# Reordered expert-weight streaming with one down-projection path, weight transposes moved into the gate-up phase, and router logits scaled after the matmul

A Trainium2 kernel in raw Bass, reviewed for correctness before it was run.

## The reference

~~~python
import jax, jax.numpy as jnp
from jax import lax
import numpy as np
D_MODEL = 1024
BATCH = 1
SEQ = 256
DEPTH = 1
CHUNK = 64
N_META = 16
POOL_WIDTH = 512
POOL_WINDOWS = (2, 4, 8, 16)
POOL_GROUPS = len(POOL_WINDOWS)
POOL_GROUP_DIM = POOL_WIDTH // POOL_GROUPS
POOL_OUT_DIM = D_MODEL // POOL_GROUPS
CONV_WIDTH = 512
CONV_KERNEL = 31
N_BRANCHES = 2
IN_COLS = POOL_WIDTH + 2 * CONV_WIDTH + N_BRANCHES * D_MODEL
N_EXPERTS = 32
TOP_K = 4
D_EXPERT = D_MODEL
SWIGLU_LIMIT = 7.0
SWIGLU_ALPHA = 1.702
MOE_BLOCK = 256
RMS_EPS = 1e-5
LN_EPS = 1e-5
kernel_name = "hybrid_pool_conformerconv_moe_block"
def rmsnorm(x, g):
    xf = x.astype(jnp.float32)
    y = xf * lax.rsqrt(jnp.mean(xf * xf, axis=-1, keepdims=True) + RMS_EPS)
    return (y * g.astype(jnp.float32)).astype(x.dtype)
def pool_mixer(u, w_grp, scale):
    b, l, _ = u.shape
    uf = u.astype(jnp.float32)
    cs = jnp.cumsum(uf, axis=1)
    t = jnp.arange(1, l + 1, dtype=jnp.float32)[None, :, None]
    outs = []
    for g, w in enumerate(POOL_WINDOWS):
        c = cs[..., g * POOL_GROUP_DIM:(g + 1) * POOL_GROUP_DIM]
        c_prev = jnp.pad(c, ((0, 0), (w, 0), (0, 0)))[:, :l]
        mean = (c - c_prev) / jnp.minimum(t, float(w))
        outs.append(mean - uf[..., g * POOL_GROUP_DIM:(g + 1) * POOL_GROUP_DIM])
    d = jnp.stack(outs, axis=2).astype(u.dtype)
    y = jnp.einsum('blgc,gcd->blgd', d, w_grp).reshape(b, l, D_MODEL)
    return y * scale
def conformer_conv(v, gt, k_dw, b_dw, ln_g, ln_b, w_pw2, b_pw2):
    a = v * jax.nn.sigmoid(gt)
    c = lax.conv_general_dilated(
        a, k_dw[:, None, :], window_strides=(1,),
        padding=[(CONV_KERNEL - 1, 0)],
        dimension_numbers=('NWC', 'WIO', 'NWC'),
        feature_group_count=CONV_WIDTH) + b_dw
    cf = c.astype(jnp.float32)
    mu = jnp.mean(cf, axis=-1, keepdims=True)
    var = jnp.mean(jnp.square(cf - mu), axis=-1, keepdims=True)
    cn = ((cf - mu) * lax.rsqrt(var + LN_EPS) * ln_g.astype(jnp.float32)
          + ln_b.astype(jnp.float32)).astype(v.dtype)
    return jax.nn.silu(cn) @ w_pw2 + b_pw2
def moe_ffn(h, router_w, router_b, w_gu, b_gu, w_dn, b_dn):
    n_tok = h.shape[0]
    logits = h.astype(jnp.float32) @ router_w.astype(jnp.float32) + router_b.astype(jnp.float32)
    top_v, top_i = lax.top_k(logits, TOP_K)
    gates = jax.nn.softmax(top_v, axis=-1)
    n_assign = n_tok * TOP_K
    e_flat = top_i.reshape(-1)
    tok_flat = jnp.arange(n_assign, dtype=jnp.int32) // TOP_K
    g_flat = gates.reshape(-1)
    order = jnp.argsort(e_flat)
    se, stok, sg = e_flat[order], tok_flat[order], g_flat[order]
    counts = jnp.bincount(e_flat, length=N_EXPERTS)
    padded = (counts + MOE_BLOCK - 1) // MOE_BLOCK * MOE_BLOCK
    start = jnp.cumsum(counts) - counts
    pend = jnp.cumsum(padded)
    pstart = pend - padded
    dest = pstart[se] + jnp.arange(n_assign, dtype=jnp.int32) - start[se]
    n_blocks = -(-n_assign // MOE_BLOCK) + N_EXPERTS
    n_slots = n_blocks * MOE_BLOCK
    slot_tok = jnp.zeros((n_slots,), jnp.int32).at[dest].set(stok)
    slot_g = jnp.zeros((n_slots,), jnp.float32).at[dest].set(sg)
    block_e = jnp.minimum(
        jnp.searchsorted(pend, jnp.arange(n_blocks, dtype=pend.dtype) * MOE_BLOCK, side='right'),
        N_EXPERTS - 1)
    def expert_block(args):
        idx, gw, e = args
        xb = h[idx]
        gu = xb @ w_gu[e] + b_gu[e]
        gate, up = gu[:, :D_EXPERT], gu[:, D_EXPERT:]
        gate = jnp.minimum(gate, SWIGLU_LIMIT)
        up = jnp.clip(up, -SWIGLU_LIMIT, SWIGLU_LIMIT)
        act = (up + 1.0) * (gate * jax.nn.sigmoid(gate * SWIGLU_ALPHA))
        y = act @ w_dn[e] + b_dn[e]
        return y * gw[:, None].astype(y.dtype)
    y = lax.map(expert_block, (slot_tok.reshape(n_blocks, MOE_BLOCK),
                               slot_g.reshape(n_blocks, MOE_BLOCK), block_e))
    return jax.ops.segment_sum(y.reshape(n_slots, D_MODEL), slot_tok, num_segments=n_tok)
def setup_inputs(seed: int = 0) -> dict:
    key = jax.random.key(seed)
    ks = jax.random.split(key, 24)
    f32 = jnp.float32
    n = lambda k, s, sc: jax.random.normal(k, s, f32) * sc
    L_ = DEPTH
    return {
        "x": n(ks[0], (BATCH, SEQ, D_MODEL), 1.0),
        "meta_tokens": n(ks[1], (N_META, D_MODEL), 1.0),
        "norm_mix_g": 1.0 + n(ks[2], (L_, D_MODEL), 0.05),
        "w_in": n(ks[3], (L_, D_MODEL, IN_COLS), D_MODEL ** -0.5),
        "b_in": n(ks[4], (L_, IN_COLS), 0.02),
        "w_pool_grp": n(ks[5], (L_, POOL_GROUPS, POOL_GROUP_DIM, POOL_OUT_DIM), POOL_GROUP_DIM ** -0.5),
        "pool_scale": 1.0 + n(ks[6], (L_, D_MODEL), 0.1),
        "w_dwconv": n(ks[7], (L_, CONV_KERNEL, CONV_WIDTH), CONV_KERNEL ** -0.5),
        "b_dwconv": n(ks[8], (L_, CONV_WIDTH), 0.02),
        "conv_ln_g": 1.0 + n(ks[9], (L_, CONV_WIDTH), 0.05),
        "conv_ln_b": n(ks[10], (L_, CONV_WIDTH), 0.02),
        "w_pw2": n(ks[11], (L_, CONV_WIDTH, D_MODEL), CONV_WIDTH ** -0.5),
        "b_pw2": n(ks[12], (L_, D_MODEL), 0.02),
        "w_out": n(ks[13], (L_, D_MODEL, D_MODEL), D_MODEL ** -0.5),
        "norm_ffn_g": 1.0 + n(ks[14], (L_, D_MODEL), 0.05),
        "router_w": n(ks[15], (L_, D_MODEL, N_EXPERTS), D_MODEL ** -0.5),
        "router_b": n(ks[16], (L_, N_EXPERTS), 0.01),
        "w_gate_up": n(ks[17], (L_, N_EXPERTS, D_MODEL, 2 * D_EXPERT), D_MODEL ** -0.5),
        "b_gate_up": n(ks[18], (L_, N_EXPERTS, 2 * D_EXPERT), 0.02),
        "w_down": n(ks[19], (L_, N_EXPERTS, D_EXPERT, D_MODEL), D_EXPERT ** -0.5),
        "b_down": n(ks[20], (L_, N_EXPERTS, D_MODEL), 0.02),
        "norm_final_g": 1.0 + n(ks[21], (D_MODEL,), 0.05),
    }
def reference(x, meta_tokens, norm_mix_g, w_in, b_in, w_pool_grp, pool_scale,
              w_dwconv, b_dwconv, conv_ln_g, conv_ln_b, w_pw2, b_pw2, w_out,
              norm_ffn_g, router_w, router_b, w_gate_up, b_gate_up, w_down, b_down,
              norm_final_g):
    bsz, seq, d = x.shape
    meta = jnp.broadcast_to(meta_tokens[None].astype(x.dtype), (bsz, N_META, d))
    h = jnp.concatenate([meta, x], axis=1)
    length = seq + N_META
    c0 = POOL_WIDTH
    c1 = c0 + CONV_WIDTH
    c2 = c1 + CONV_WIDTH
    c3 = c2 + D_MODEL
    for l in range(DEPTH):
        xn = rmsnorm(h, norm_mix_g[l])
        proj = xn @ w_in[l] + b_in[l]
        u = proj[..., :c0]
        v = proj[..., c0:c1]
        gt = proj[..., c1:c2]
        g_a = proj[..., c2:c3]
        g_b = proj[..., c3:]
        y_a = pool_mixer(u, w_pool_grp[l], pool_scale[l])
        y_b = conformer_conv(v, gt, w_dwconv[l], b_dwconv[l], conv_ln_g[l], conv_ln_b[l],
                             w_pw2[l], b_pw2[l])
        mixed = jax.nn.sigmoid(g_a) * y_a + jax.nn.sigmoid(g_b) * y_b
        h = h + mixed @ w_out[l]
        hn = rmsnorm(h, norm_ffn_g[l]).reshape(bsz * length, d)
        h = h + moe_ffn(hn, router_w[l], router_b[l], w_gate_up[l], b_gate_up[l],
                        w_down[l], b_down[l]).reshape(bsz, length, d)
    h = rmsnorm(h, norm_final_g)
    return h[:, N_META:]
_drawn_inputs = setup_inputs
def setup_inputs(seed=0):
    import zlib
    import numpy as np
    out = dict(_drawn_inputs(seed))
    spreads = {}
    factors = {'b_gate_up': 5.768, 'b_down': 6.568}
    for name, (base, spread) in spreads.items():
        noise = np.random.default_rng([zlib.crc32(name.encode()), seed]).standard_normal(out[name].shape)
        drawn = base * np.exp(spread * noise) if base else spread * noise
        out[name] = __import__('jax').numpy.asarray(drawn.astype(out[name].dtype))
    for name, factor in factors.items():
        out[name] = (out[name] * factor).astype(out[name].dtype)
    return out
~~~

## The kernel before

This version passed the check below.

Parts that the change does not touch are left out, as marked.

~~~python
from contextlib import ExitStack
import concourse.bass as bass
from concourse import mybir
ALU = mybir.AluOpType
ACT = mybir.ActivationFunctionType
F32 = mybir.dt.float32
I32 = mybir.dt.int32
U32 = mybir.dt.uint32
AX_X = mybir.AxisListType.X
P = 128
RMS_EPS = 1e-5
LN_EPS = 1e-5
SWIGLU_LIMIT = 7.0
SWIGLU_ALPHA = 1.702
TOP_K = 4
POOL_WINDOWS = (2, 4, 8, 16)
SLOTS = 64
def block_kernel(nc, x, meta_tokens, norm_mix_g, w_in, b_in, w_pool_grp, pool_scale, w_dwconv, b_dwconv,
                 conv_ln_g, conv_ln_b, w_pw2, b_pw2, w_out, norm_ffn_g, router_w, router_b, w_gate_up,
                 b_gate_up, w_down, b_down, norm_final_g, out):
    SEQ, D = x.shape[1], x.shape[2]
    META = meta_tokens.shape[0]
    L = SEQ + META
    CW = w_dwconv.shape[2]
    TAPS = w_dwconv.shape[1]
    E = router_w.shape[2]
    F = w_down.shape[2]
    KC = D // P
    FC = F // P
    CC = CW // P
    TT = SEQ // P
    PAIRS = E // 2
    PAD = TAPS - 1 - META
    LP = L + PAD
    assert (KC, FC, CC, TT, E) == (8, 8, 4, 2, 32) and PAD >= 0
    with ExitStack() as ctx:
        def sb(name, shape, dt=F32):
            return ctx.enter_context(nc.sbuf_tensor(name, shape, dt))
        def sem(name):
            return ctx.enter_context(nc.semaphore(name))
# ... lines 41 to 68 left out
        ps = ctx.enter_context(nc.psum_tensor("ps", [P, 8, 512], F32))
# ... lines 70 to 114 left out
        ON_ACT = ("b_in", "g_mix", "b_dw", "ln_g")
        ON_SP = ("ln_b", "b_pw2", "scale", "g_ffn")
        def col(name, m, k=1):
            o = rows[name][0] + m
            return par[:, 0, o:o + k]
        def tap(k, c):
            return par[:, 1, k * CC + c:k * CC + c + 1]
        def wide(ap, k, w):
            return ap.unsqueeze(2).to_broadcast([P, k, w])
        def bank(b, a, w):
            return ps[:, b, 0:a * w].rearrange("p (a w) -> p a w", w=w)
        BLOCKS = [("v", CW, 12), ("gt", 2 * CW, 14), ("u", 0, 0), ("gA", 3 * CW, 2), ("gA", 3 * CW + 512, 4),
# ... lines 127 to 201 left out
        gu_used = sem("gu_used")
        dn_used = sem("dn_used")
        pick_made = sem("pick_made")
        weigh_made = sem("weigh_made")
        gathered = sem("gathered")
        turned = sem("turned")
        xg_ready = sem("xg_ready")
        spread_ready = sem("spread_ready")
        clamped = sem("clamped")
        sig_ready = sem("sig_ready")
        gated = sem("gated")
        act_ready = sem("act_ready")
        act_turned = sem("act_turned")
        actT_ready = sem("actT_ready")
        y_ready = sem("y_ready")
        scattered = sem("scattered")
        h_added = sem("h_added")
        place_moved = sem("place_moved")
        gfin_in = sem("gfin_in")
        out_ready = sem("out_ready")
        stored = sem("stored")
        NP = 28
        STEPS = PAIRS + 2 * E
        block = ctx.enter_context(nc.Block())
        @block.sync
        def _(sp):
            for t in range(TT):
                sp.dma_start(h[:, t, :], x[0, t * P:(t + 1) * P, :]).then_inc(x_in[t], 16)
            sp.dma_start(meta, meta_tokens).then_inc(meta_in, 16)
            sp.wait_ge(stage_clear, 1)
            for name in ON_SP:
                r0, k, ap = rows[name]
                sp.dma_start(stage[r0:r0 + k, 0, :], ap.rearrange("o (r c) -> (o r) c", c=P)).then_inc(stage_in, 16)
            sp.dma_start(stage[0:TAPS * CC, 1, :], w_dwconv.rearrange("o k (r c) -> (o k r) c", c=P)
                         ).then_inc(stage_in, 16)
            def load_block(i, j, part):
                c0 = BLOCKS[i][1]
# ... lines 239 to 248 left out
            sp.dma_start(rw[:, :, :], router_w[0].rearrange("(k p) e -> p k e", p=P)).then_inc(router_in, 16)
            sp.dma_start(rb[:, :], router_b[0].partition_broadcast(P)).then_inc(router_in, 16)
            sp.dma_start(pw2_sb, w_pw2[0].rearrange("(c p) n -> p c n", p=P)).then_inc(pw2_in, 16)
            sp.wait_ge(proj_done, 8)
            sp.dma_start(wout_sb, w_out[0].rearrange("(c p) n -> p c n", p=P)).then_inc(wout_in, 16)
            def load_gu(e, j):
                k = j % KC
                sp.dma_start(gu_ring[:, j, :], w_gate_up[0, e, k * P:(k + 1) * P, :]).then_inc(gu_in[j], 16)
            def load_dn(e, f):
                sp.dma_start(dn_ring[:, f, :].rearrange("p (j n) -> p j n", j=2),
                             w_down[0, e, 2 * f * P:2 * (f + 1) * P, :].rearrange("(j p) n -> p j n", p=P)
                             ).then_inc(dn_in[f], 16)
            def load_bias(e, i):
                sp.dma_start(bias[0:4, i, :], b_gate_up[0, e, :].rearrange("(r c) -> r c", c=512)
# ... lines 263 to 265 left out
            load_bias(0, 0)
            load_bias(1, 1)
            for j in range(16):
                if j < 10 and j % 2 == 0:
                    sp.wait_ge(proj_done, 12 + 4 * (j // 2))
                if j == 10:
                    sp.wait_ge(pw2_done, 4)
                if j == 12:
                    sp.wait_ge(wout_done, 4)
                load_gu(j // KC, j)
            sp.wait_ge(logits_done, TT)
            sp.wait_ge(place_ready, 1)
            sp.wait_ge(gates_ready, TT)
            for f in range(4):
                load_dn(0, f)
            def load_gu_of(e, i, n):
                for j in range(i * KC, (i + 1) * KC):
                    sp.wait_ge(gu_used, 16 * (n - 1) + j + 1)
                    load_gu(e, j)
                sp.wait_ge(dn_used, 8 * (n - 1) + 4 * i + 1)
                load_bias(e, i)
            def load_dn_of(e, i, n):
                for f in range(4):
                    sp.wait_ge(dn_used, 8 * n + 4 * (i - 1) + f + 1)
                    load_dn(e, f)
            with sp.Fori(1, PAIRS) as n:
                load_gu_of(2 * n, 0, n)
                load_dn_of(2 * n - 1, 1, n - 1)
                load_gu_of(2 * n + 1, 1, n)
                load_dn_of(2 * n, 0, n)
            for f in range(4):
                sp.wait_ge(gu_used, 16 * (PAIRS - 1) + f + 1)
                sp.dma_start(gu_ring[:, f, :].rearrange("p (j n) -> p j n", j=2),
                             w_down[0, E - 1, 2 * f * P:2 * (f + 1) * P, :].rearrange("(j p) n -> p j n", p=P)
                             ).then_inc(gu_in[f], 16)
            sp.wait_ge(flag_ready, 1)
            over = sp.value_load(flag[0:1, 0:1], min_val=0, max_val=1)
            with sp.If(over):
                sp.wait_ge(dn_used, 8 * PAIRS)
                with sp.Fori(0, 2) as r:
                    with sp.Fori(0, E) as e:
                        n = PAIRS + E * r + e
                        load_gu_of(e, 0, n)
                        load_gu_of(e, 1, n)
                        load_dn_of(e, 0, n)
                        load_dn_of(e, 1, n)
                sp.wait_ge(act_ready, 2 * STEPS)
            sp.wait_ge(act_ready, 2 * PAIRS)
            sp.dma_start(gfin, norm_final_g.partition_broadcast(P)).then_inc(gfin_in, 16)
            for t in range(TT):
                sp.wait_ge(out_ready, t + 1)
                sp.dma_start(out[0, t * P:(t + 1) * P, :], outb[:, t, :]).then_inc(stored, 16)
            sp.wait_ge(stored, 16 * TT)
        @block.gpsimd
        def _(pool):
            nc.gpsimd.memset(ident[:], 0.0).then_inc(consts_a, 1)
            nc.gpsimd.memset(ones[:], 1.0).then_inc(consts_a, 1)
            nc.gpsimd.memset(seg[:, :, :], 0.0).then_inc(consts_a, 1)
            pool.wait_ge(consts_a, 1)
            nc.gpsimd.affine_select(out=ident[:], in_=ident[:], compare_op=ALU.not_equal, fill=1.0, base=0,
                                    pattern=[[-1, P]], channel_multiplier=1).then_inc(consts_made, 1)
            pool.wait_ge(consts_a, 3)
# ... lines 328 to 331 left out
            nc.gpsimd.iota(iota[:], pattern=[[1, 2 * SLOTS]], base=0, channel_multiplier=0,
                           allow_small_or_imprecise_dtypes=True).then_inc(consts_made, 1)
            pool.wait_ge(proj_read, 12)
            pool.wait_ge(glu_ready, 4)
            src, dst = uT, sumA
            for lv in range(4):
# ... lines 338 to 343 left out
                nc.gpsimd.tensor_tensor(dst[:, lv - do:CC - do, lo:L], src[:, lv - so:CC - so, lo:L],
                                        src[:, lv - so:CC - so, lo - w:L - w], ALU.add).then_inc(pool_step, 1)
                src, dst = (sumA, sumB) if lv % 2 == 0 else (sumB, sumA)
            pool.wait_ge(pool_step, 4)
            for g, w in enumerate(POOL_WINDOWS):
                s = (sumA[:, g, META:L] if g % 2 == 0 else sumB[:, g - 1, META:L])
                nc.gpsimd.tensor_scalar(s, s, 1.0 / w, None, ALU.mult).then_inc(pool_step, 1)
            for g in range(CC):
                s = (sumA[:, g, META:L] if g % 2 == 0 else sumB[:, g - 1, META:L])
# ... lines 353 to 360 left out
        def _(act):
# ... lines 362 to 368 left out
            for i in range(TT + 1):
                root(i, i + 1, P if i < TT else META)
            def evacuate(n, dst, func, name, m, w=SEQ):
                act.wait_ge(proj_done, n + 1)
                nc.scalar.activation(dst, ps[:, n % 4, 0:w], func, bias=col("b_in", m)).then_inc(proj_read, 1)
            act.wait_ge(par_ready, 1)
            for c in range(CC):
# ... lines 376 to 384 left out
            for m in range(KC):
                act.wait_ge(pool_done, 2 * (m // 2) + 2)
                nc.scalar.activation(mix[:, m, :], ps[:, 4 + m // 2, (m % 2) * SEQ:(m % 2 + 1) * SEQ], ACT.Copy,
                                     scale=col("scale", m)).then_inc(ya_ready, 1)
            for m in range(4, KC):
                act.wait_ge(ya_gated, m - 3)
                evacuate(12 + m, gasig[:, m % 4, :], ACT.Sigmoid, "b_in", 3 * CC + m)
            for m in range(KC):
# ... lines 393 to 400 left out
                if m == 4:
                    act.wait_ge(normed, 1)
                    for c in range(CC):
                        nc.scalar.activation(conv[:, c, :], conv[:, c, :], ACT.Identity, bias=col("ln_b", c),
                                             scale=col("ln_g", c)).then_inc(affine_done, 1)
                    act.wait_ge(affine_done, CC)
                    nc.scalar.activation(cvsig, conv, ACT.Sigmoid).then_inc(cvsig_ready, 1)
            for t in range(TT):
                root(3 + t, TT + 1 + t + 1)
            for t in range(TT):
                act.wait_ge(negmax_ready, t + 1)
                nc.scalar.activation(expl[:, t, :], logits[:, t, :], ACT.Exp, bias=negmax[:, t:t + 1]
                                     ).then_inc(exp_ready, 1)
            def step(n):
                act.wait_ge(turned, n + 1)
                nc.scalar.activation(spread[:, :, :], bank(6, 2, SEQ), ACT.Copy).then_inc(spread_ready, 1)
                for i in range(2):
                    act.wait_ge(clamped, 4 * n + 2 * i + 1)
                    nc.scalar.activation(sig[:, :], work[:, 0, :], ACT.Sigmoid, scale=SWIGLU_ALPHA
                                         ).then_inc(sig_ready, 1)
                    act.wait_ge(act_turned, 2 * n + i + 1)
                    nc.scalar.activation(actT[:, i, :, :], bank(4 + i, FC // 2, P), ACT.Copy).then_inc(actT_ready, 1)
                for i in range(2):
                    act.wait_ge(dn_used, 8 * n + 4 * (i + 1))
                    nc.scalar.activation(acts[:, i, :], ps[:, 6 + i, :], ACT.Copy).then_inc(y_ready, 1)
            with act.Fori(0, PAIRS) as n:
                step(n)
            act.wait_ge(h_added, 4 * PAIRS + 4)
            act.wait_ge(flag_ready, 1)
            over = act.value_load(flag[0:1, 0:1], min_val=0, max_val=1)
            with act.If(over):
                with act.Fori(PAIRS, STEPS) as n:
                    step(n)
                act.wait_ge(h_added, 4 * STEPS + 4)
            for t in range(TT):
                root(5 + t, 2 * TT + 1 + t + 1)
        @block.vector
        def _(dve):
            nc.vector.memset(stage, 0.0).then_inc(stage_clear, 1)
            nc.vector.memset(glu[:, :, 0:PAD], 0.0).then_inc(pads_made, 1)
            def mean(i, k, src, scratch, rows_=P):
                if k > 1:
                    dve.wait_ge(squared, k - 1)
# ... lines 444 to 446 left out
                nc.vector.tensor_scalar(ss[0:rows_, i:i + 1], ss[0:rows_, i:i + 1], 1.0 / D, RMS_EPS, ALU.mult,
                                        ALU.add).then_inc(meaned, 1)
            def invert(i, k, rows_=P):
                dve.wait_ge(rooted, k)
                nc.vector.reciprocal(rstd[0:rows_, i:i + 1], ss[0:rows_, i:i + 1]).then_inc(inverted, 1)
                dve.wait_ge(inverted, k)
            for i in range(TT + 1):
# ... lines 454 to 459 left out
            dve.wait_ge(par_turned, 1)
            nc.vector.tensor_copy(par[:, :, :], bank(2, 2, P)).then_inc(par_ready, 1)
            dve.wait_ge(par_ready, 1)
            for i in range(TT + 1):
                if i < TT:
                    invert(i, i + 1)
                    nc.vector.tensor_scalar(hs[:, i, :], h[:, i, :], rstd[:, i:i + 1], None, ALU.mult
                                            ).then_inc(scaled, 1)
                else:
                    invert(i, i + 1, META)
                    nc.vector.tensor_scalar(meta, meta, rstd[0:META, i:i + 1], None, ALU.mult).then_inc(scaled, 1)
            for q in range(2 * TT):
                t, hf = q // 2, q % 2
                dve.wait_ge(x_turned, q + 1)
                nc.vector.tensor_tensor(xnT[:, 4 * hf:4 * hf + 4, META + t * P:META + (t + 1) * P], bank(4 + q, 4, P),
                                        wide(col("g_mix", 4 * hf, 4), 4, P), ALU.mult).then_inc(xnT_ready, 1)
            dve.wait_ge(x_turned, 2 * TT + 1)
            nc.vector.tensor_tensor(xnT[:, :, 0:META], bank(0, KC, META), wide(col("g_mix", 0, KC), KC, META),
                                    ALU.mult).then_inc(xnT_ready, 1)
            for c in range(CC):
                dve.wait_ge(proj_read, 4 + c + 1)
# ... lines 481 to 495 left out
            nc.vector.scalar_tensor_tensor(conv, ps[:, 4, 0:SEQ].unsqueeze(1).to_broadcast([P, CC, SEQ]), -1.0 / CW,
                                           conv, ALU.mult, ALU.add).then_inc(centred, 1)
            dve.wait_ge(var_summed, 1)
            nc.vector.tensor_scalar(lnr, ps[:, 5, 0:SEQ], 1.0 / CW, LN_EPS, ALU.mult, ALU.add
                                    ).then_inc(var_ready, 1)
            dve.wait_ge(dev_ready, 1)
            nc.vector.reciprocal(lnr, lnr).then_inc(lnr_ready, 1)
            dve.wait_ge(lnr_ready, 1)
            nc.vector.tensor_tensor(conv, conv, lnr.unsqueeze(1).to_broadcast([P, CC, SEQ]), ALU.mult
                                    ).then_inc(normed, 1)
            dve.wait_ge(cvsig_ready, 1)
            nc.vector.tensor_tensor(conv, conv, cvsig, ALU.mult).then_inc(silu_ready, 1)
            dve.wait_ge(proj_read, NP)
            dve.wait_ge(ya_gated, KC)
            for q in range(KC // 2):
                dve.wait_ge(pw2_done, q + 1)
                for m in (2 * q, 2 * q + 1):
                    nc.vector.scalar_tensor_tensor(gbsig[:, m, :], ps[:, 4 + q, (m % 2) * SEQ:(m % 2 + 1) * SEQ],
                                                   col("b_pw2", m), gbsig[:, m, :], ALU.add, ALU.mult
                                                   ).then_inc(yb_gated, 1)
                dve.wait_ge(yb_gated, 2 * q + 2)
                nc.vector.tensor_tensor(mix[:, 2 * q:2 * q + 2, :], mix[:, 2 * q:2 * q + 2, :],
                                        gbsig[:, 2 * q:2 * q + 2, :], ALU.add).then_inc(mix_ready, 1)
            for t in range(TT):
                for hf in range(2):
                    dve.wait_ge(wout_done, 2 * t + hf + 1)
                    nc.vector.tensor_tensor(h[:, t, hf * 512:(hf + 1) * 512], h[:, t, hf * 512:(hf + 1) * 512],
                                            ps[:, 2 * t + hf, :], ALU.add).then_inc(h_added, 1)
                dve.wait_ge(h_added, 2 * t + 2)
                mean(3 + t, TT + 1 + t + 1, h[:, t, :], junk_ffn)
                invert(3 + t, TT + 1 + t + 1)
                nc.vector.tensor_scalar(hs[:, t, :], h[:, t, :], rstd[:, 3 + t:4 + t], None, ALU.mult
                                        ).then_inc(scaled, 1)
            for q in range(2 * TT):
                t, hf = q // 2, q % 2
                dve.wait_ge(hs_turned, q + 1)
                nc.vector.tensor_tensor(hT[:, 4 * hf:4 * hf + 4, t * P:(t + 1) * P], bank(4 + q, 4, P),
                                        wide(col("g_ffn", 4 * hf, 4), 4, P), ALU.mult).then_inc(hT_ready, 1)
            dve.wait_ge(router_in, 32)
            dve.wait_ge(consts_made, 4)
            for t in range(TT):
                dve.wait_ge(logits_done, t + 1)
                nc.vector.tensor_tensor(logits[:, t, :], ps[:, t, 0:E], rb[:, :], ALU.add).then_inc(logits_ready, 1)
            for t in range(TT):
                dve.wait_ge(logits_ready, t + 1)
                nc.vector.max(top[:, t, :], logits[:, t, :]).then_inc(top_ready, 1)
            for t in range(TT):
                dve.wait_ge(top_ready, t + 1)
                nc.vector.max_index(topi[:, t, :], top[:, t, :], logits[:, t, :]).then_inc(topi_ready, 1)
                nc.vector.tensor_scalar(negmax[:, t:t + 1], top[:, t, 0:1], -1.0, None, ALU.mult
                                        ).then_inc(negmax_ready, 1)
            for t in range(TT):
                dve.wait_ge(topi_ready, t + 1)
                nc.vector.tensor_copy(topf[:, t, :], topi[:, t, :]).then_inc(topf_ready, 1)
            for k in range(TOP_K):
                for t in range(TT):
                    if k == 0:
                        dve.wait_ge(topf_ready, t + 1)
                        ins = nc.vector.tensor_scalar(chosen[:, t, 0, :], iota[:, 0:E], topf[:, t, 0:1], None,
                                                      ALU.is_equal)
                    else:
                        dve.wait_ge(chosen_step, TT * (k - 1) + t + 1)
                        ins = nc.vector.scalar_tensor_tensor(chosen[:, t, k, :], iota[:, 0:E], topf[:, t, k:k + 1],
# ... lines 559 to 561 left out
            for t in range(TT):
                dve.wait_ge(exp_ready, t + 1)
                nc.vector.scalar_tensor_tensor(expl[:, t, :], expl[:, t, :], 1.0, chosen[:, t, TOP_K - 1, :],
                                               ALU.mult, ALU.mult, accum_out=esum[:, t:t + 1]).then_inc(esum_ready, 1)
            dve.wait_ge(esum_ready, TT)
            nc.vector.reciprocal(erec[:, :], esum[:, :]).then_inc(erec_ready, 1)
# ... lines 568 to 572 left out
            for t in range(TT):
                nc.vector.scalar_tensor_tensor(place[:, t, 0:E], ps[:, 2, t * E:(t + 1) * E], 1.0,
                                               chosen[:, t, TOP_K - 1, :], ALU.add, ALU.mult).then_inc(place_a, 1)
            nc.vector.reduce_max(most[:, :], ps[0:1, 2, TT * E:(TT + 1) * E], AX_X).then_inc(most_ready, 1)
            dve.wait_ge(place_a, TT)
            nc.vector.tensor_scalar(place[:, :, 0:E], place[:, :, 0:E], -1.0, None, ALU.add).then_inc(place_ready, 1)
            dve.wait_ge(most_ready, 1)
            nc.vector.tensor_scalar(flag[:, :], most[:, :], float(SLOTS), None, ALU.is_gt).then_inc(flag_ready, 1)
            dve.wait_ge(gates_ready, TT)
            dve.wait_ge(place_ready, 1)
            iota_pair = iota[:, 0:SLOTS].unsqueeze(1).unsqueeze(1).to_broadcast([P, TT, 2, SLOTS])
            iota_one = iota[:, :].unsqueeze(1).to_broadcast([P, TT, 2 * SLOTS])
            def select_pair(n, e, first=False):
                if not first:
                    dve.wait_ge(gathered, 2 * n)
# ... lines 588 to 590 left out
                if not first:
                    dve.wait_ge(turned, n)
                dve.wait_ge(pick_made, n + 1)
                for t in range(TT):
                    nc.vector.tensor_tensor(
                        weigh[:, t, :, :, :],
                        pick[:, t, :].rearrange("p (i s) -> p i s", i=2).unsqueeze(2).to_broadcast([P, 2, 2, SLOTS]),
                        gates[:, t, bass.ds(e, 2)].unsqueeze(2).unsqueeze(3).to_broadcast([P, 2, 2, SLOTS]),
                        ALU.mult).then_inc(weigh_made, 1)
            def select_one(n, e):
                dve.wait_ge(gathered, 2 * n)
                nc.vector.tensor_tensor(pick[:, :, :], iota_one,
                                        place[:, :, bass.ds(e, 1)].to_broadcast([P, TT, 2 * SLOTS]),
                                        ALU.is_equal).then_inc(pick_made, 1)
                dve.wait_ge(turned, n)
                dve.wait_ge(pick_made, n + 1)
                for t in range(TT):
                    nc.vector.tensor_tensor(
                        weigh[:, t, :, :, :],
                        pick[:, t, :].rearrange("p (i s) -> p i s", i=2).unsqueeze(2).to_broadcast([P, 2, 2, SLOTS]),
                        gates[:, t, bass.ds(e, 1)].unsqueeze(2).unsqueeze(3).to_broadcast([P, 2, 2, SLOTS]),
                        ALU.mult).then_inc(weigh_made, 1)
            def gather_gain(n):
                for q in range(2):
                    dve.wait_ge(gathered, 2 * n + q + 1)
                    nc.vector.tensor_tensor(xg[:, 4 * q:4 * q + 4, :], bank(4 + q, 4, P),
                                            wide(col("g_ffn", 4 * q, 4), 4, P), ALU.mult).then_inc(xg_ready, 1)
            def swiglu(n, i):
                dve.wait_ge(gu_used, 16 * n + 8 * (i + 1))
                if i:
                    dve.wait_ge(act_ready, 2 * n + i)
# ... lines 622 to 625 left out
                dve.wait_ge(sig_ready, 2 * n + i + 1)
                nc.vector.tensor_tensor(sig[:, :], work[:, 0, :], sig[:, :], ALU.mult).then_inc(gated, 1)
                dve.wait_ge(gated, 2 * n + i + 1)
                dve.wait_ge(clamped, 4 * n + 2 * i + 2)
                nc.vector.scalar_tensor_tensor(acts[:, i, :], work[:, 1, :], 1.0, sig[:, :], ALU.add, ALU.mult
                                               ).then_inc(act_ready, 1)
            def add_outputs(n):
                for q in range(4):
                    t, hf = q // 2, q % 2
                    dve.wait_ge(scattered, 4 * n + q + 1)
                    if q == 0:
                        dve.wait_ge(h_added, 4 * n + 4)
                    nc.vector.tensor_tensor(h[:, t, hf * 512:(hf + 1) * 512], h[:, t, hf * 512:(hf + 1) * 512],
                                            ps[:, q, :], ALU.add).then_inc(h_added, 1)
            select_pair(0, 0, first=True)
            with dve.Fori(0, PAIRS - 1) as n:
# ... lines 642 to 649 left out
            add_outputs(PAIRS - 1)
            dve.wait_ge(h_added, 4 * PAIRS + 4)
            dve.wait_ge(flag_ready, 1)
            over = dve.value_load(flag[0:1, 0:1], min_val=0, max_val=1)
            with dve.If(over):
                for r in range(2):
# ... lines 656 to 658 left out
                    with dve.Fori(0, E) as e:
# ... lines 660 to 664 left out
                        add_outputs(n)
                dve.wait_ge(h_added, 4 * STEPS + 4)
            for t in range(TT):
                mean(5 + t, 2 * TT + 1 + t + 1, h[:, t, :], junk2)
# ... lines 669 to 671 left out
                nc.vector.scalar_tensor_tensor(outb[:, t, :], h[:, t, :], rstd[:, 5 + t:6 + t], gfin,
                                               ALU.mult, ALU.mult).then_inc(out_ready, 1)
        @block.tensor
        def _(pe):
# ... lines 676 to 681 left out
            for q in range(2 * TT):
                pe.wait_ge(scaled, q // 2 + 1)
                for i in range(4):
                    c = 4 * (q % 2) + i
                    ins = nc.tensor.transpose(ps[:, 4 + q, i * P:(i + 1) * P], hs[:, q // 2, c * P:(c + 1) * P],
                                              ident[:])
                ins.then_inc(x_turned, 1)
            pe.wait_ge(scaled, TT + 1)
            for c in range(KC):
                ins = nc.tensor.transpose(ps[:, 0, c * META:(c + 1) * META], meta[:, c * P:(c + 1) * P],
# ... lines 692 to 710 left out
            for m in range(KC):
                g = m // 2
                pe.wait_ge(pooled, g + 1)
                mm(ps[:, 4 + m // 2, (m % 2) * SEQ:(m % 2 + 1) * SEQ], wpool[:, g, (m % 2) * P:(m % 2 + 1) * P],
                   uT[:, g, META:L], start=True, stop=True).then_inc(pool_done, 1)
            for n in range(16, 21):
                project(n)
# ... lines 718 to 733 left out
            for m in range(KC):
                for c in range(CC):
                    ins = mm(ps[:, 4 + m // 2, (m % 2) * SEQ:(m % 2 + 1) * SEQ], pw2_sb[:, c, m * P:(m + 1) * P],
                             conv[:, c, :], start=c == 0, stop=c == CC - 1)
                if m % 2:
                    ins.then_inc(pw2_done, 1)
            pe.wait_ge(wout_in, 16)
            pe.wait_ge(proj_read, NP)
            for t in range(TT):
                for m in range(KC):
                    if t == 0:
                        pe.wait_ge(mix_ready, m // 2 + 1)
                    for hf in range(2):
                        ins = mm(ps[:, 2 * t + hf, :], mix[:, m, t * P:(t + 1) * P],
                                 wout_sb[:, m, hf * 512:(hf + 1) * 512], start=m == 0, stop=m == KC - 1)
                        if m == KC - 1:
                            ins.then_inc(wout_done, 1)
            for q in range(2 * TT):
                pe.wait_ge(scaled, TT + 1 + q // 2 + 1)
                for i in range(4):
                    c = 4 * (q % 2) + i
                    ins = nc.tensor.transpose(ps[:, 4 + q, i * P:(i + 1) * P], hs[:, q // 2, c * P:(c + 1) * P],
                                              ident[:])
                ins.then_inc(hs_turned, 1)
            pe.wait_ge(router_in, 32)
            for t in range(TT):
                pe.wait_ge(hT_ready, 2 * t + 2)
                for k in range(KC):
                    ins = mm(ps[:, t, 0:E], hT[:, k, t * P:(t + 1) * P], rw[:, k, :], start=k == 0, stop=k == KC - 1)
                ins.then_inc(logits_done, 1)
            pe.wait_ge(chosen_step, TT * TOP_K)
            last = [chosen[:, t, TOP_K - 1, :] for t in range(TT)]
            mm(ps[:, 2, 0:E], earlier[:], last[0], start=True, stop=True)
            mm(ps[:, 2, E:2 * E], earlier[:], last[1], start=True, stop=False)
            mm(ps[:, 2, E:2 * E], ones[:], last[0], start=False, stop=True)
            mm(ps[:, 2, 2 * E:3 * E], ones[:], last[0], start=True, stop=False)
            mm(ps[:, 2, 2 * E:3 * E], ones[:], last[1], start=False, stop=True).then_inc(prefix_done, 1)
            def step(n, last=False, over=False):
                pe.wait_ge(pick_made, n + 1)
                for c in range(KC):
                    for t in range(TT):
                        ins = mm(ps[:, 4 + c // 4, (c % 4) * P:(c % 4 + 1) * P], hs[:, t, c * P:(c + 1) * P],
                                 pick[:, t, :], start=t == 0, stop=t == TT - 1)
                    if c % 4 == 3:
                        ins.then_inc(gathered, 1)
                pe.wait_ge(weigh_made, 2 * n + 2)
                for i in range(2):
                    for t in range(TT):
                        ins = nc.tensor.transpose(ps[:, 6, i * SEQ + t * P:i * SEQ + (t + 1) * P],
                                                  weigh[:, t, i, :, :].rearrange("p a b -> p (a b)"), ident[:])
                ins.then_inc(turned, 1)
                def turn_acts(i):
                    pe.wait_ge(act_ready, 2 * n + i + 1)
                    for b in range(FC // 2):
                        ins = nc.tensor.transpose(ps[:, 4 + i, b * P:(b + 1) * P], acts[:, i, b * P:(b + 1) * P],
                                                  ident[:])
                    ins.then_inc(act_turned, 1)
                def scatter(i):
                    pe.wait_ge(y_ready, 2 * n + i + 1)
                    for t in range(TT):
                        for hf in range(2):
                            ins = mm(ps[:, 2 * t + hf, :], spread[hf * SLOTS:(hf + 1) * SLOTS, i, t * P:(t + 1) * P],
                                     acts[hf * SLOTS:(hf + 1) * SLOTS, i, :], start=i == 0, stop=i == 1)
                            if i == 1:
                                ins.then_inc(scattered, 1)
                pe.wait_ge(h_added, 4 * n + 4)
                for i in range(2):
                    for k in range(KC):
                        if i == 0 and k % 4 == 0:
                            pe.wait_ge(xg_ready, 2 * n + k // 4 + 1)
                        if k == KC - 1:
                            pe.wait_ge(bias_in[i], 32 * n + 32)
                            for g in range(2):
                                for hf in range(2):
                                    mm(ps[hf * SLOTS:(hf + 1) * SLOTS, 2 * i + g, :], seg[:, 2 * g + hf, :],
                                       bias[:, i, :], start=False, stop=False)
                        pe.wait_ge(gu_in[i * KC + k], 16 * n + (32 if over and i * KC + k < 4 else 16))
                        for g in range(2):
                            for hf in range(2):
                                ins = mm(ps[hf * SLOTS:(hf + 1) * SLOTS, 2 * i + g, :],
                                         xg[:, k, i * SLOTS:(i + 1) * SLOTS],
                                         gu_ring[:, i * KC + k, g * F + hf * 512:g * F + (hf + 1) * 512],
                                         start=k == 0, stop=k == KC - 1)
                        ins.then_inc(gu_used, 1)
                        if i == 1 and k == 3:
                            turn_acts(0)
                pe.wait_ge(spread_ready, n + 1)
                for i in range(2):
                    pe.wait_ge(actT_ready, 2 * n + i + 1)
                    for hf in range(2):
                        mm(ps[hf * SLOTS:(hf + 1) * SLOTS, 6 + i, :], seg[:, 4 + hf, :], bias[:, i, :],
                           start=True, stop=False)
                    for f in range(4):
                        if last and i:
                            pe.wait_ge(gu_in[f], 16 * PAIRS + 16)
                        else:
                            pe.wait_ge(dn_in[f], 32 * n + 16 * (i + 1) - (16 if over else 0))
                        dn = gu_ring if last and i else dn_ring
                        for j in range(2):
                            c = 2 * f + j
                            for hf in range(2):
                                ins = mm(ps[hf * SLOTS:(hf + 1) * SLOTS, 6 + i, :],
                                         actT[:, i, c % 4, (c // 4) * SLOTS:(c // 4 + 1) * SLOTS],
                                         dn[:, f, j * D + hf * 512:j * D + (hf + 1) * 512],
                                         start=False, stop=c == FC - 1)
                        ins.then_inc(dn_used, 1)
                        if i == 0 and f == 2:
                            turn_acts(1)
                        if i == 1 and f == 2:
                            scatter(0)
                scatter(1)
            with pe.Fori(0, PAIRS - 1) as n:
                step(n)
            step(PAIRS - 1, last=True)
            pe.wait_ge(flag_ready, 1)
            over = pe.value_load(flag[0:1, 0:1], min_val=0, max_val=1)
            with pe.If(over):
                with pe.Fori(PAIRS, STEPS) as n:
                    step(n, over=True)
_INS = ["x", "meta_tokens", "norm_mix_g", "w_in", "b_in", "w_pool_grp", "pool_scale", "w_dwconv", "b_dwconv",
        "conv_ln_g", "conv_ln_b", "w_pw2", "b_pw2", "w_out", "norm_ffn_g", "router_w", "router_b", "w_gate_up",
        "b_gate_up", "w_down", "b_down", "norm_final_g"]
def kernel(**inputs):
    import numpy as _np
    import concourse.bacc as _bacc
    from concourse import mybir as _mybir
    from concourse.bass_utils import run_bass_kernel_spmd as _run
    nc = _bacc.Bacc("TRN2", target_bir_lowering=False, num_devices=1)
    arrays, args = {}, []
    for name in _INS:
        a = _np.ascontiguousarray(inputs[name])
        arrays[f"in_{name}"] = a
        args.append(nc.dram_tensor(f"in_{name}", a.shape, _mybir.dt.from_np(a.dtype), kind="ExternalInput").ap())
    args.append(nc.dram_tensor("out_0", inputs["x"].shape, _mybir.dt.float32, kind="ExternalOutput").ap())
# ... lines 868 to 871 left out
~~~

## The change

The change shortens the path into the router. The PE transposes the raw residual `h` as soon as each half is added, and the RMS factor is applied to the logits afterwards, so the transposes no longer wait for the norm. In the expert loop the PE defers the gate-weight transposes until four gate-up chunks are issued. SP uses one load order for the first trips and another after `CATCH_UP`. The last expert's down weights go through `dn_ring` like all others, so the `last` and `over` special cases disappear.

~~~diff
--- before.py
+++ after.py
@@ -219,8 +219,9 @@
         place_moved = sem("place_moved")
         gfin_in = sem("gfin_in")
         out_ready = sem("out_ready")
         stored = sem("stored")
+        CATCH_UP = 6
         NP = 28
         STEPS = PAIRS + 2 * E
         block = ctx.enter_context(nc.Block())
         @block.sync
@@ -277,37 +278,45 @@
             sp.wait_ge(place_ready, 1)
             sp.wait_ge(gates_ready, TT)
             for f in range(4):
                 load_dn(0, f)
-            def load_gu_of(e, i, n):
-                for j in range(i * KC, (i + 1) * KC):
+            def load_gu_of(e, i, n, k0=0, k1=KC):
+                for j in range(i * KC + k0, i * KC + k1):
                     sp.wait_ge(gu_used, 16 * (n - 1) + j + 1)
                     load_gu(e, j)
+            def load_bias_of(e, i, n):
                 sp.wait_ge(dn_used, 8 * (n - 1) + 4 * i + 1)
                 load_bias(e, i)
             def load_dn_of(e, i, n):
                 for f in range(4):
                     sp.wait_ge(dn_used, 8 * n + 4 * (i - 1) + f + 1)
                     load_dn(e, f)
-            with sp.Fori(1, PAIRS) as n:
+            with sp.Fori(1, CATCH_UP) as n:
                 load_gu_of(2 * n, 0, n)
+                load_gu_of(2 * n + 1, 1, n, 0, 3)
+                load_bias_of(2 * n, 0, n)
                 load_dn_of(2 * n - 1, 1, n - 1)
+                load_gu_of(2 * n + 1, 1, n, 3, KC)
+                load_bias_of(2 * n + 1, 1, n)
+                load_dn_of(2 * n, 0, n)
+            with sp.Fori(CATCH_UP, PAIRS) as n:
+                load_dn_of(2 * n - 1, 1, n - 1)
+                load_gu_of(2 * n, 0, n)
+                load_bias_of(2 * n, 0, n)
                 load_gu_of(2 * n + 1, 1, n)
+                load_bias_of(2 * n + 1, 1, n)
                 load_dn_of(2 * n, 0, n)
-            for f in range(4):
-                sp.wait_ge(gu_used, 16 * (PAIRS - 1) + f + 1)
-                sp.dma_start(gu_ring[:, f, :].rearrange("p (j n) -> p j n", j=2),
-                             w_down[0, E - 1, 2 * f * P:2 * (f + 1) * P, :].rearrange("(j p) n -> p j n", p=P)
-                             ).then_inc(gu_in[f], 16)
+            load_dn_of(E - 1, 1, PAIRS - 1)
             sp.wait_ge(flag_ready, 1)
             over = sp.value_load(flag[0:1, 0:1], min_val=0, max_val=1)
             with sp.If(over):
-                sp.wait_ge(dn_used, 8 * PAIRS)
                 with sp.Fori(0, 2) as r:
                     with sp.Fori(0, E) as e:
                         n = PAIRS + E * r + e
                         load_gu_of(e, 0, n)
+                        load_bias_of(e, 0, n)
                         load_gu_of(e, 1, n)
+                        load_bias_of(e, 1, n)
                         load_dn_of(e, 0, n)
                         load_dn_of(e, 1, n)
                 sp.wait_ge(act_ready, 2 * STEPS)
             sp.wait_ge(act_ready, 2 * PAIRS)
@@ -515,28 +524,36 @@
                                                    ).then_inc(yb_gated, 1)
                 dve.wait_ge(yb_gated, 2 * q + 2)
                 nc.vector.tensor_tensor(mix[:, 2 * q:2 * q + 2, :], mix[:, 2 * q:2 * q + 2, :],
                                         gbsig[:, 2 * q:2 * q + 2, :], ALU.add).then_inc(mix_ready, 1)
+            def turn_gain(t):
+                for hf in range(2):
+                    dve.wait_ge(hs_turned, 2 * t + hf + 1)
+                    nc.vector.tensor_tensor(hT[:, 4 * hf:4 * hf + 4, t * P:(t + 1) * P], bank(4 + 2 * t + hf, 4, P),
+                                            wide(col("g_ffn", 4 * hf, 4), 4, P), ALU.mult).then_inc(hT_ready, 1)
             for t in range(TT):
                 for hf in range(2):
                     dve.wait_ge(wout_done, 2 * t + hf + 1)
                     nc.vector.tensor_tensor(h[:, t, hf * 512:(hf + 1) * 512], h[:, t, hf * 512:(hf + 1) * 512],
                                             ps[:, 2 * t + hf, :], ALU.add).then_inc(h_added, 1)
-                dve.wait_ge(h_added, 2 * t + 2)
-                mean(3 + t, TT + 1 + t + 1, h[:, t, :], junk_ffn)
-                invert(3 + t, TT + 1 + t + 1)
-                nc.vector.tensor_scalar(hs[:, t, :], h[:, t, :], rstd[:, 3 + t:4 + t], None, ALU.mult
-                                        ).then_inc(scaled, 1)
-            for q in range(2 * TT):
-                t, hf = q // 2, q % 2
-                dve.wait_ge(hs_turned, q + 1)
-                nc.vector.tensor_tensor(hT[:, 4 * hf:4 * hf + 4, t * P:(t + 1) * P], bank(4 + q, 4, P),
-                                        wide(col("g_ffn", 4 * hf, 4), 4, P), ALU.mult).then_inc(hT_ready, 1)
+                if t == 0:
+                    dve.wait_ge(h_added, 2)
+                    mean(3, TT + 2, h[:, 0, :], junk_ffn)
+                    invert(3, TT + 2)
+                    nc.vector.tensor_scalar(hs[:, 0, :], h[:, 0, :], rstd[:, 3:4], None, ALU.mult).then_inc(scaled, 1)
+                    turn_gain(0)
+            turn_gain(1)
+            dve.wait_ge(h_added, 4)
+            mean(4, TT + 3, h[:, 1, :], junk_ffn)
+            invert(4, TT + 3)
+            nc.vector.tensor_scalar(hs[:, 1, :], h[:, 1, :], rstd[:, 4:5], None, ALU.mult).then_inc(scaled, 1)
+            dve.wait_ge(scaled, 2 * TT + 1)
             dve.wait_ge(router_in, 32)
             dve.wait_ge(consts_made, 4)
             for t in range(TT):
                 dve.wait_ge(logits_done, t + 1)
-                nc.vector.tensor_tensor(logits[:, t, :], ps[:, t, 0:E], rb[:, :], ALU.add).then_inc(logits_ready, 1)
+                nc.vector.scalar_tensor_tensor(logits[:, t, :], ps[:, t, 0:E], rstd[:, 3 + t:4 + t], rb, ALU.mult,
+                                               ALU.add).then_inc(logits_ready, 1)
             for t in range(TT):
                 dve.wait_ge(logits_ready, t + 1)
                 nc.vector.max(top[:, t, :], logits[:, t, :]).then_inc(top_ready, 1)
             for t in range(TT):
@@ -748,12 +765,12 @@
                                  wout_sb[:, m, hf * 512:(hf + 1) * 512], start=m == 0, stop=m == KC - 1)
                         if m == KC - 1:
                             ins.then_inc(wout_done, 1)
             for q in range(2 * TT):
-                pe.wait_ge(scaled, TT + 1 + q // 2 + 1)
+                pe.wait_ge(h_added, q + 1)
                 for i in range(4):
                     c = 4 * (q % 2) + i
-                    ins = nc.tensor.transpose(ps[:, 4 + q, i * P:(i + 1) * P], hs[:, q // 2, c * P:(c + 1) * P],
+                    ins = nc.tensor.transpose(ps[:, 4 + q, i * P:(i + 1) * P], h[:, q // 2, c * P:(c + 1) * P],
                                               ident[:])
                 ins.then_inc(hs_turned, 1)
             pe.wait_ge(router_in, 32)
             for t in range(TT):
@@ -767,22 +784,23 @@
             mm(ps[:, 2, E:2 * E], earlier[:], last[1], start=True, stop=False)
             mm(ps[:, 2, E:2 * E], ones[:], last[0], start=False, stop=True)
             mm(ps[:, 2, 2 * E:3 * E], ones[:], last[0], start=True, stop=False)
             mm(ps[:, 2, 2 * E:3 * E], ones[:], last[1], start=False, stop=True).then_inc(prefix_done, 1)
-            def step(n, last=False, over=False):
+            def step(n):
                 pe.wait_ge(pick_made, n + 1)
                 for c in range(KC):
                     for t in range(TT):
                         ins = mm(ps[:, 4 + c // 4, (c % 4) * P:(c % 4 + 1) * P], hs[:, t, c * P:(c + 1) * P],
                                  pick[:, t, :], start=t == 0, stop=t == TT - 1)
                     if c % 4 == 3:
                         ins.then_inc(gathered, 1)
-                pe.wait_ge(weigh_made, 2 * n + 2)
-                for i in range(2):
-                    for t in range(TT):
-                        ins = nc.tensor.transpose(ps[:, 6, i * SEQ + t * P:i * SEQ + (t + 1) * P],
-                                                  weigh[:, t, i, :, :].rearrange("p a b -> p (a b)"), ident[:])
-                ins.then_inc(turned, 1)
+                def turn_weights():
+                    pe.wait_ge(weigh_made, 2 * n + 2)
+                    for i in range(2):
+                        for t in range(TT):
+                            ins = nc.tensor.transpose(ps[:, 6, i * SEQ + t * P:i * SEQ + (t + 1) * P],
+                                                      weigh[:, t, i, :, :].rearrange("p a b -> p (a b)"), ident[:])
+                    ins.then_inc(turned, 1)
                 def turn_acts(i):
                     pe.wait_ge(act_ready, 2 * n + i + 1)
                     for b in range(FC // 2):
                         ins = nc.tensor.transpose(ps[:, 4 + i, b * P:(b + 1) * P], acts[:, i, b * P:(b + 1) * P],
@@ -806,16 +824,18 @@
                             for g in range(2):
                                 for hf in range(2):
                                     mm(ps[hf * SLOTS:(hf + 1) * SLOTS, 2 * i + g, :], seg[:, 2 * g + hf, :],
                                        bias[:, i, :], start=False, stop=False)
-                        pe.wait_ge(gu_in[i * KC + k], 16 * n + (32 if over and i * KC + k < 4 else 16))
+                        pe.wait_ge(gu_in[i * KC + k], 16 * n + 16)
                         for g in range(2):
                             for hf in range(2):
                                 ins = mm(ps[hf * SLOTS:(hf + 1) * SLOTS, 2 * i + g, :],
                                          xg[:, k, i * SLOTS:(i + 1) * SLOTS],
                                          gu_ring[:, i * KC + k, g * F + hf * 512:g * F + (hf + 1) * 512],
                                          start=k == 0, stop=k == KC - 1)
                         ins.then_inc(gu_used, 1)
+                        if i == 0 and k == 3:
+                            turn_weights()
                         if i == 1 and k == 3:
                             turn_acts(0)
                 pe.wait_ge(spread_ready, n + 1)
                 for i in range(2):
@@ -823,34 +843,29 @@
                     for hf in range(2):
                         mm(ps[hf * SLOTS:(hf + 1) * SLOTS, 6 + i, :], seg[:, 4 + hf, :], bias[:, i, :],
                            start=True, stop=False)
                     for f in range(4):
-                        if last and i:
-                            pe.wait_ge(gu_in[f], 16 * PAIRS + 16)
-                        else:
-                            pe.wait_ge(dn_in[f], 32 * n + 16 * (i + 1) - (16 if over else 0))
-                        dn = gu_ring if last and i else dn_ring
+                        pe.wait_ge(dn_in[f], 32 * n + 16 * (i + 1))
                         for j in range(2):
                             c = 2 * f + j
                             for hf in range(2):
                                 ins = mm(ps[hf * SLOTS:(hf + 1) * SLOTS, 6 + i, :],
                                          actT[:, i, c % 4, (c // 4) * SLOTS:(c // 4 + 1) * SLOTS],
-                                         dn[:, f, j * D + hf * 512:j * D + (hf + 1) * 512],
+                                         dn_ring[:, f, j * D + hf * 512:j * D + (hf + 1) * 512],
                                          start=False, stop=c == FC - 1)
                         ins.then_inc(dn_used, 1)
                         if i == 0 and f == 2:
                             turn_acts(1)
                         if i == 1 and f == 2:
                             scatter(0)
                 scatter(1)
-            with pe.Fori(0, PAIRS - 1) as n:
+            with pe.Fori(0, PAIRS) as n:
                 step(n)
-            step(PAIRS - 1, last=True)
             pe.wait_ge(flag_ready, 1)
             over = pe.value_load(flag[0:1, 0:1], min_val=0, max_val=1)
             with pe.If(over):
                 with pe.Fori(PAIRS, STEPS) as n:
-                    step(n, over=True)
+                    step(n)
 _INS = ["x", "meta_tokens", "norm_mix_g", "w_in", "b_in", "w_pool_grp", "pool_scale", "w_dwconv", "b_dwconv",
         "conv_ln_g", "conv_ln_b", "w_pw2", "b_pw2", "w_out", "norm_ffn_g", "router_w", "router_b", "w_gate_up",
         "b_gate_up", "w_down", "b_down", "norm_final_g"]
 def kernel(**inputs):
~~~

## The check

The check is the build for the chip, then a run in the instruction-level simulator with its race detector on. The run must end, and the outputs must be finite and agree with the reference within bounds. The ways it can end:

A. it passes
B. a data race: two accesses to the same memory (SBUF, PSUM or DRAM) that nothing orders, a PSUM bank conflict among them
C. a semaphore race: a wait that different increments can meet, or an increment or clear that is not ordered with a wait and can change what the wait sees
D. deadlock or hang: instructions wait on each other for ever, whether the build finds the cycle, the simulator stops, or the run times out
E. NaN or inf turns up in an output or on the way
F. wrong values: finite, but they differ from the reference by more than the check allows
G. a read of memory that was never written or still holds another tile's data, or an access out of bounds
H. the build refuses the kernel: no space, an operand or instruction that the hardware rules do not allow, or a check of the builder such as low-precision accumulation
I. the chip stops the program with an error

## The review, before the run

**Expert weight counts.** `gu_in[j]` gets 16 from the prologue and 16 per trip, so it reaches 16n+16 for step n, which is what the PE now waits for. `dn_in[f]` is 16 after `load_dn(0, f)`. At n=1, `load_dn_of(2 * n - 1, 1, n - 1)` makes it 32 and `load_dn_of(2 * n, 0, n)` makes it 48. The PE asks for 32n+16(i+1): 16, 32, 48. The tail `load_dn_of(E - 1, 1, PAIRS - 1)` reaches 512 = 32·15+32. The overflow trips continue at 32n+16 and 32n+32, so dropping the `-16` correction is consistent. `bias_in[i]` still gains 32 per step against 32n+32.

**Ring reuse.** A gate-up slot is rewritten after `gu_used` 16(n-1)+j+1. A down slot for i=1 is rewritten after 8n+f+1, and for i=0 after 8(n-1)+4+f+1. Each threshold is the last read of that slot. The bias waits for `dn_used` 8(n-1)+4i+1, which follows the down-bias matmul that reads it. Removing the `dn_used, 8 * PAIRS` wait is sound, because `gu_ring` no longer holds down weights.

**Deadlock on SP.** In trips 1 to 5, the first SP wait on `dn_used` is 8(n-1)+1. It needs step n-1's gate-up, biases and first down half, all issued one trip earlier. `load_dn_of(2n-1, …)` needs only that first half, and the second half then needs only those loads. The order from trip 6 closes the same way.

**`turned` moved.** The PE now needs `h_added` 4n+4 and `xg_ready` 2n+1 before `turn_weights()`. DVE's next select waits for `turned` n+1. There is no cycle if `gather_gain(n)` precedes that select in the hidden loop body. That is the natural order, since xg is urgent. `add_outputs(n-1)` belongs to the previous trip. `weigh_made` 2n+2 comes from a select before `gather_gain(n)`.

**PSUM.** Bank 6 is free at `turn_weights()`: `scatter` waited for `y_ready`. The open accumulation is in banks 0 and 1; the transposes clear bits only in bank 6. ACT copies bank 6 before the PE passes `spread_ready`. `turn_acts` reuses banks 4 and 5 after both `xg_ready` waits.

**Router front end.** Transpose q reads a half of `h` published by `h_added` q+1. PE program order puts all output-projection matmuls before it. The Trainium skill's TensorE page says matmuls finish in program order, so `hs_turned` also covers those reads. Banks 4–7 were drained before `mix_ready` 4. Logits banks 0 and 1 were read before `h_added` 2. `hT_ready` totals 4. DVE's `turn_gain(0)` does not block the PE, which needs only `h_added` 1 and 2 there.

**`hs`.** The PE no longer waits on the later `scaled` values. `dve.wait_ge(scaled, 2 * TT + 1)` covers 3+2=5 increments before any `pick_made`, so the gather's read is ordered.

**Numerics.** (hᵀg)·W·rstd + rb equals the old logits up to fp32 rounding. A top-4 flip needs a near tie. `hs` still feeds the gather, and xg still applies the gain. `invert` waits before `rstd` is used as a scalar.

**Least trust.** Second-token-tile `mean(4, …, junk_ffn)` now runs after both `turn_gain` calls, while the PE may be reading `hT`. If `junk_ffn` shared storage with `hT`, that would be a race; the allocation is not shown. `hT` is also the only new candidate for overlap: `gu_ring` is excluded, since its reload after `wout_done` 4 would already have raced. The second doubt is bare `rb` where earlier code wrote `rb[:, :]`. Other operands, such as `gfin` and `conv`, are passed bare, but they may be views.

Chances: A 76%, B 6%, C 1%, D 4%, E 1%, F 4%, G 1%, H 6%, I 1%.

Forecast: A

## The result

The version passed the check.

## Which parts matter

Each of these was run through the same check:

- the change without its part at lines 519 to 538 (from `for t in range(TT):`) of the kernel before: gave wrong values ("output 0 (1, 256, 1024): relative error 2.545e-02 (under 2e-2 is asked for); farthest at (0, 72, 575): 1.1346105337142944 for 0.4692237675189972")

## Why

**Router scaling.** The PE now transposes raw `h`, so `hT` holds `h` times the gain with no RMS factor. That factor is one number per token. It commutes with the contraction over features and can be applied to the logits. Partition p of `ps[:, t, 0:E]` and of `rstd[:, 3 + t:4 + t]` is the same token, and `rb` is added after the product. `invert` ends in `dve.wait_ge(inverted, k)`, so `rstd` is ready.

The run without the part at lines 519 to 538 is the evidence that this scaling matters. That run kept the PE transposing `h` but added `rb` to unscaled logits, and it gave relative error 2.545e-02. The softmax then sees logits whose matmul part is off by the factor of the token's RMS. How much of the error came from changed gates and how much from changed expert choices is not shown.

**Residual halves.** Transpose q reads half q%2 of tile q//2. DVE adds the halves in that order, so `pe.wait_ge(h_added, q + 1)` names exactly that half. Banks 4 to 7 were read before the `mix_ready` values that the PE has already awaited. Had `turn_gain(1)` stood before the second tile's adds, DVE would have waited for `hs_turned` while the PE waited for `h_added` 3.

**`hs`.** Its old guard on the PE is gone. `dve.wait_ge(scaled, 2 * TT + 1)` covers 3 + 2 = 5 increments, and it stands before DVE's `pick_made`, on which the gather waits. The partial run lacked this wait and reported wrong values. Since it did not end in a data race, the race detector did not need the wait in that run.

**Weight order on SP.** In trip n, `load_dn_of(2 * n - 1, 1, n - 1)` waits for `dn_used` 8(n-1)+1 to 8(n-1)+4, which is step n-1's first half. `load_bias_of(2 * n + 1, 1, n)` waits for 8(n-1)+5, in the second half. On the PE, `dn_in` 32(n-1)+32 is awaited before the matmuls that raise `dn_used` to 8(n-1)+5. In both loops SP issues the down load before that bias load. Swapping them would leave SP waiting for the PE, and the PE waiting for a load that SP had not reached. That swap was not run.

**Counts.** `dn_in[f]` gets 16 before the loops, 32 in each of 15 trips and 16 from `load_dn_of(E - 1, 1, PAIRS - 1)`, which makes 512 = 32·15+32. `gu_in` carries only gate-up loads, so 16n+16 holds for every step. Keeping the old 32 in the overflow steps would ask `gu_in` for an increment that no load can make before the PE moves on. Whether the inputs took the overflow branch is not shown.

**Weight transposes.** In step n the PE now waits for `xg_ready` 2n+1 before `turn_weights()` signals `turned` n+1. If DVE placed the next select before `gather_gain(n)`, DVE would wait for `turned` while the PE waited for `xg_ready`. The loop body is left out, but the run ended. Bank 6 is free because the previous step's `scatter` waited for `y_ready`. Bank 6 is also not the bank of the open gate-up group.

Only the change without the DVE front-end part was run separately. For the streaming and transpose changes, the arguments above rest on the counts and on the pass of the whole.

## On a chip

The pass says nothing about whether the new load order or the `CATCH_UP` split is faster, and no run shown took place on a chip. The Trainium skill's PSUM page says that engines meeting in one bank and quadrant raise an error on the chip. By the code, the early transposes go to banks 4 to 7 while DVE's adds read banks 0 to 3, and `turn_gain` reads each of banks 4 to 7 after the `hs_turned` for that bank, so no meeting shows among these accesses.

## The review in hindsight

The forecast was right. Among the steps that carried the argument were the `dn_in` count (512 against 32·15+32), the dependence of step n-1's second down half on loads that SP can already issue, and "covers 3+2=5 increments" for `hs`.

The two doubts it ranked last, `junk_ffn` sharing storage with `hT` and the bare `rb`, both rest on lines left out. The pass closes them for this check. The condition on `gather_gain(n)` preceding the next select was stated as a condition, which was correct for a loop body that is not printed.

Numerics got four short sentences, on rounding, near ties, the operands of the gather and the wait before `rstd`, and none of them was wrong. Its formula puts `rstd` on the logits, but the review did not spell out that this is now the only thing normalising the router. The partial run shows that the result depends on this part.

## What to carry to other kernels

When a per-row scale is moved from before a matmul to after it, check that it is constant along the contraction, that its partition is still the same row, and that the bias is added after it. Change both ends together: with the producer's part of the change in and the consumer's part out, the run above gave 2.545e-02 against a limit of 2e-2, an error that a looser bound would have let through. When loads on one queue are reordered, write each wait as a number and check that everything it needs from that queue was issued earlier on it. When a special case leaves a semaphore, recount every later threshold on it.
